# A change to a kernel

A Trainium2 kernel in raw Bass. Each change is traced through the code before it is run; then its result is given, and at the end why.

## The inputs

From the reference program:

~~~python
D_MODEL = 1024
BATCH = 1
SEQ = 256
DEPTH = 2
N_EVEN = (DEPTH + 1) // 2
N_ODD = DEPTH // 2
GLA_HEADS = 4
GLA_DK = 64
GLA_DV = 128
GLA_GATE_RANK = 16
GLA_GATE_TAU = 16.0
GLA_CHUNK = 64
DSA_HEADS = 4
DSA_HEAD_DIM = 128
IDX_HEADS = 8
IDX_DIM = 64
DSA_TOPK = 256
POOL_WINDOWS = (2, 4, 8, 16)
POOL_GROUPS = 4
POOL_CH = 128
SB_HEADS = 4
SB_HEAD_DIM = 128
BLOCK_Q = 128
ROPE_THETA = 10000.0
NORM_EPS = 1e-6
D_FF = ((8 * D_MODEL + 3 * 256 - 1) // (3 * 256)) * 256
AB_SPLITS = (GLA_HEADS * GLA_DK, GLA_HEADS * GLA_DK, GLA_HEADS * GLA_DV, GLA_GATE_RANK,
             GLA_HEADS * GLA_DV,
             DSA_HEADS * DSA_HEAD_DIM, DSA_HEADS * DSA_HEAD_DIM, DSA_HEADS * DSA_HEAD_DIM,
             IDX_HEADS * IDX_DIM, IDX_DIM, IDX_HEADS)
AB_IN = sum(AB_SPLITS)
D_MIX_AB = GLA_HEADS * GLA_DV + DSA_HEADS * DSA_HEAD_DIM
CD_SPLITS = (POOL_GROUPS * POOL_CH, SB_HEADS * SB_HEAD_DIM, SB_HEADS * SB_HEAD_DIM,
             SB_HEADS * SB_HEAD_DIM)
def setup_inputs(seed=0):
    out = dict(first_inputs(seed))
    for name, value in second_inputs(seed + 1).items():
        if name != "x":
            out[name + "_2"] = value
    return out
def setup_inputs(seed=0):
    import zlib
    import numpy as np
    out = dict(_drawn_inputs(seed))
    spreads = {}
    factors = {'gla_gate_b': 8.0,
     'dsa_q_norm': 5.413,
     'dsa_k_norm': 6.76,
     'sb_q_norm': 5.036,
     'sb_k_norm': 4.875,
     'lambda_q1_2': 6.035,
     'lambda_k1_2': 5.227,
     'lambda_q2_2': 2.91,
     'attn_subln_g_2': 4.968,
     'ffn_norm_g_2': 4.506,
     'final_norm_g_2': 2.716}
    for name, (base, spread) in spreads.items():
        noise = np.random.default_rng([zlib.crc32(name.encode()), seed]).standard_normal(out[name].shape)
        drawn = base * np.exp(spread * noise) if base else spread * noise
        out[name] = __import__('jax').numpy.asarray(drawn.astype(out[name].dtype))
    for name, factor in factors.items():
        out[name] = (out[name] * factor).astype(out[name].dtype)
    return out
~~~

## The kernel

This version passes the check below. Parts that the changes do not touch are left out, as marked.

~~~python
import math
import concourse.bass as bass
from concourse import mybir
from concourse.alu_op_type import AluOpType as ALU
F32 = mybir.dt.float32
I32 = mybir.dt.int32
ACT = mybir.ActivationFunctionType
AX = mybir.AxisListType.X
T = 256
M = 16
L = T + M
D = 1024
KC = D // 128
FF = 2816
EPS = 1e-6
RING = 5
SLOT = 4096
NBANK = 8
NEG = -1.0e30
OUT_OF_LIST = -3.0e30
E_N = 16
CAP = 2 * L // E_N
FE = 2048
GROUP = 3
MAGIC = 12582912.0
TILES = ((0, 128), (128, 128), (256, 16))
CONSTS = [
# ... lines 28 to 31 left out
VECS = [
# ... lines 33 to 36 left out
def offsets(table):
    at, out = 0, {}
    for name, n in table:
        out[name] = (at, n)
        at += n
    return out, at
COFF, CN = offsets(CONSTS)
VOFF, VN = offsets(VECS)
SMALL = 16 + 64 + 8 + 16
STOP = None
class Queue:
    def __init__(self, eng, sem):
        self.e, self.sem, self.n, self.seen = eng, sem, 0, {}
    def after(self, *toks):
        for t in toks:
            if t is None:
                continue
            if isinstance(t, list):
                self.after(*t)
                continue
            sem, v, key = t
            if self.seen.get(key, 0) < v:
                self.e.wait_ge(sem, v)
                self.seen[key] = v
        return self.e
    def done(self, ins):
        self.n += 1
        ins.then_inc(self.sem, 1)
        return (self.sem, self.n, id(self.sem))
    @property
    def last(self):
        return (self.sem, self.n, id(self.sem)) if self.n else None
def build(nc, A, out):
    sbt = nc.alloc_sbuf_tensor
    pe = Queue(nc.tensor, nc.alloc_semaphore("s_pe"))
    dv = Queue(nc.vector, nc.alloc_semaphore("s_dv"))
    ac = Queue(nc.scalar, nc.alloc_semaphore("s_ac"))
    po = Queue(nc.gpsimd, nc.alloc_semaphore("s_po"))
    sp = Queue(nc.sync, nc.alloc_semaphore("s_sp"))
    C = sbt("C", [128, CN], F32)
    VC = sbt("VC", [128, VN], F32)
    X = sbt("X", [128, KC, L], F32)
    H = sbt("H", [128, KC, L], F32)
    WS = sbt("WS", [128, KC, SMALL], F32)
    GUP = sbt("GUP", [17, 256], F32)
    POS = sbt("POS", [128, T], I32)
    MOD = sbt("MOD", [128, 2, 48], F32)
    SA = sbt("SA", [128, 4, 8], F32)
    CND = sbt("CND", [128, 8], F32)
    RS = sbt("RS", [128, 4, L], F32)
    RING_T = sbt("RING_T", [128, RING, SLOT], F32)
    SCN = 22400
    SCR = sbt("SCR", [128, SCN], F32)
    banks = [nc.alloc_psum_tensor(f"P{i}", [128, 512], F32) for i in range(NBANK)]
    def cc(name, a=0, b=None):
        o, n = COFF[name]
        return C[:, o + a:o + (n if b is None else b)]
    def vv(name, a=0, b=None):
        o, n = VOFF[name]
        return VC[:, o + a:o + (n if b is None else b)]
    dma_n = [0]
    def load(q, dst, src, *toks):
        dma_n[0] += 1
        sem = nc.alloc_semaphore(f"s_ld{dma_n[0]}")
        q.after(*toks).dma_start(dst, src).then_inc(sem, 16)
        return (sem, 16, id(sem))
    at = [0]
    def phase():
        at[0] = 0
        toks = [pe.last, dv.last, ac.last, po.last]
        for q in (pe, dv, ac, po):
            q.after(toks)
    def sc(*shape):
        n = math.prod(shape)
        a = SCR[:, at[0]:at[0] + n]
        at[0] += n
        assert at[0] <= SCN, at[0]
        if len(shape) == 1:
            return a
        return shaped(a, *shape)
    def shaped(a, *shape):
        names = "abcd"[:len(shape)]
        spec = f"p ({' '.join(names)}) -> p {' '.join(names)}"
        return a.rearrange(spec, **{c: s for c, s in zip(names[1:], shape[1:])})
# ... lines 121 to 123 left out
        def __init__(self):
            self.i = turn[0] % NBANK
            turn[0] += 1
            assert freed[self.i] is not None, f"bank {self.i} is held"
            pe.after(*freed[self.i])
            freed[self.i] = None
            self.t = banks[self.i]
        def v(self, *shape):
            n = math.prod(shape)
            a = self.t[:, 0:n]
            if len(shape) == 1:
                return a
            if len(shape) == 2:
                return a.rearrange("p (a b) -> p a b", b=shape[1])
            return a.rearrange("p (a b c) -> p a b c", b=shape[1], c=shape[2])
        def free(self, *toks):
            freed[self.i] = list(toks)
    slot_sem = [nc.alloc_semaphore(f"s_w{i}") for i in range(RING)]
# ... lines 142 to 161 left out
        def free(self, *toks):
            slot_free[self.i] = list(toks)
    def mm(o, lhsT, rhs, start, stop, **kw):
        return nc.tensor.matmul(o, lhsT, rhs, start=start, stop=stop, **kw)
    t_c = load(ac, C[:, :], A["consts"])
    t_v = load(ac, VC[:, :], A["vecs"])
    t_x = load(ac, X[:, :, :], A["xt"].rearrange("p (k t) -> p k t", k=KC))
# ... lines 169 to 173 left out
    ident, ones = cc("ident"), cc("ones")
    eps, one = cc("eps"), cc("one")
    def bc(ap, *shape):
        return ap.to_broadcast([128, *shape])
    def act(o, i, f, *toks, **kw):
        return ac.done(ac.after(*toks).activation(o, i, f, **kw))
    def tt(o, a, b, op, *toks):
        return dv.done(dv.after(*toks).tensor_tensor(o, a, b, op))
    def ts(o, a, s1, s2, op0, op1, *toks):
        if op1 is None:
            return dv.done(dv.after(*toks).tensor_scalar(o, a, s1, None, op0))
        return dv.done(dv.after(*toks).tensor_scalar(o, a, s1, s2, op0, op1))
    def stt(o, a, s, b, op0, op1, *toks):
        return dv.done(dv.after(*toks).scalar_tensor_tensor(out=o, in0=a, scalar=s, in1=b, op0=op0, op1=op1))
    def ptt(o, a, b, op, *toks):
        return po.done(po.after(*toks).tensor_tensor(o, a, b, op))
    def rstd(r, ps, n, t_ps, bank, work):
        v, a = work
        t3 = ts(v, ps, 1.0 / n, EPS, ALU.mult, ALU.add, t_ps)
        bank.free(t3)
        t1 = act(a, v, ACT.Ln, t3)
        t2 = act(a, a, ACT.Exp, t1, scale=-0.5)
        t4 = tt(r, a, a, ALU.mult, t2)
        t5 = stt(v, v, -0.5, r, ALU.mult, ALU.mult, t3, t4)
        return stt(r, v, 1.5, a, ALU.add, ALU.mult, t5)
    sq_t = SCR[:, SCN - KC * L:SCN].rearrange("p (k t) -> p k t", k=KC)
    def norm(c0, scale, shift, t_in, dst):
# ... lines 201 to 211 left out
        toks = []
# ... lines 213 to 218 left out
        return toks
    def proj_fm(wap, t_w, h, t_h, nchunk, n, use, j0=0):
        for j in range(nchunk):
            b = Bank()
            pe.after(t_w)
            for k in range(KC):
                pe.after(t_h[k])
                ins = mm(b.t[:, 0:n], wap[:, k, j * 128:(j + 1) * 128], h[:, k, :], k == 0, k == KC - 1)
            use(j0 + j, b.t[:, 0:n], pe.done(ins), b)
    def win(src, c, n):
        return src.rearrange("(k p) n -> p k n", p=128)[:, :, c:c + n]
    t_cond = act(CND[:, :], vv("c"), ACT.Silu)
# ... lines 231 to 245 left out
    def adjusted(layer, part):
        o = SA[:, 2 * layer + part, :]
        w = vv("ffn_norm" if part else "mix_norm", layer * 8, layer * 8 + 8)
        s = MOD[:, layer, 24 * part + 8:24 * part + 16]
        return o, MOD[:, layer, 24 * part:24 * part + 8], stt(o, s, 1.0, w, ALU.add, ALU.mult, mod_tok[layer])
    def gate_cols(layer, part):
        return MOD[:, layer, 24 * part + 16:24 * part + 24]
    def out_proj(wd, mix, t_mix, n, c0, gate, t_g):
        toks = []
        for i in range(2):
            w = Weights(win(wd, i * 512, 512), SLOT)
            def use(j, ps, t, b):
                xs = X[:, j, c0:L]
                if gate is None:
                    t = tt(xs, ps, xs, ALU.add, t)
                else:
                    t = stt(xs, ps, gate[:, j:j + 1], xs, ALU.mult, ALU.add, t, t_g)
                b.free(t)
                toks.append(t)
# ... lines 265 to 267 left out
    HX = H[:, :, M:L]
    for i in range(4):
        ada(0, i)
    def token_major(wap, t_w, h, t_h, n, dst, tiles):
        toks = []
        for i, (r, m) in enumerate(tiles):
            b = Bank()
            pe.after(t_w)
            for k in range(KC):
                pe.after(t_h[k])
                ins = mm(b.t[0:m, 0:n], h[:, k, r:r + m], wap[:, k, 0:n], k == 0, k == KC - 1)
            t = act(dst[0:m, i, :], b.t[0:m, 0:n], ACT.Copy, pe.done(ins))
            b.free(t)
            toks.append(t)
        return toks
    def head_norm(src, n4, n, t_src, r, work, sqb):
        step = (512 // n) * n
        tot = n4 * n
        t_sq = act(sqb, src, ACT.Square, t_src, dv.last, pe.last)
        tok = None
        for a in range(0, tot, step):
            e = min(a + step, tot)
            b = Bank()
            pe.after(t_sq)
            t = pe.done(mm(b.t[:, 0:e - a], ones, sqb[:, a:e], True, True))
            tok = rstd(r[:, a:e], b.t[:, 0:e - a], 128, t, b, (work[0][:, a:e], work[1][:, a:e]))
        return tok
# ... lines 295 to 313 left out
    def ab_mixer():
# ... lines 315 to 317 left out
        t_h = norm(M, sA, sB, t_x, H)
        h = HX
        MIX = sc(KC, T)
        TR = sc(4, 2 * T)
        COS, SIN = sc(2, T), sc(2, T)
# ... lines 323 to 360 left out
        for half in range(2):
# ... lines 362 to 364 left out
        IK = sc(1, T)
# ... lines 366 to 372 left out
        IW = sc(2, 8)
# ... lines 374 to 381 left out
        t1 = act(gt, b.t[:, :], ACT.Abs, t)
        t2 = ts(ga, b.t[:, :], 0.0, None, ALU.min, None, t1)
        b.free(t1, t2)
        t1 = act(gt, gt, ACT.Exp, t1, scale=-1.0)
        t1 = act(gt, gt, ACT.Ln, t1, bias=one)
        t_ga = tt(ga, ga, gt, ALU.subtract, t1, t2)
        IQ = sc(4, T)
        w = Weights(win(w_in, 3088, 512), SLOT)
        toks_iq = []
        def use_iq(j, ps, t, b):
            t = act(IQ[:, j, :], ps, ACT.Copy, t)
            b.free(t)
            toks_iq.append(t)
# ... lines 395 to 397 left out
        GQ, GK = sc(2, T), sc(2, T)
        w = Weights(win(w_in, 0, 512), SLOT)
        t_qk = []
        def use_qk(j, ps, t, b):
            o = GQ[:, j, :] if j < 2 else GK[:, j - 2, :]
            t = act(o, ps, ACT.Copy, t, scale=0.125 if j < 2 else 1.0)
            b.free(t)
            t_qk.append(t)
# ... lines 406 to 414 left out
        BT = sc(8, 64)
# ... lines 416 to 419 left out
        t1 = tt(E1, BT, bc(BT[:, :, 31:32], 8, 64), ALU.subtract, t_b)
        t3 = tt(E3, bc(BT[:, :, 63:64], 8, 64), BT, ALU.subtract, t_b)
        t2 = act(E2, E1, ACT.Exp, t1, scale=-1.0)
        t1 = act(E1, E1, ACT.Exp, t2)
# ... lines 424 to 428 left out
        QE, KE, KD, QD = sc(8, 64), sc(8, 64), sc(8, 64), sc(8, 64)
# ... lines 430 to 434 left out
        V = sc(2, 512)
# ... lines 436 to 439 left out
        AT = sc(2, 4, 128)
        t_z = po.done(po.e.memset(AT.rearrange("p a b c -> p (a b c)"), 0.0))
# ... lines 442 to 464 left out
        KDT = sc(2, 256)
        t_kdt = act(KDT.rearrange("p a b -> p (a b)"), b.t[:, :], ACT.Copy, t)
        b.free(t_kdt)
        S = sc(3, 2, 128)
# ... lines 469 to 486 left out
        OT = sc(4, T)
# ... lines 488 to 509 left out
        IQR = shaped(TR.rearrange("p a b -> p (a b)")[:, 1024:2048], 4, T)
        t_iq = rope(IQR, IQ, cc("rot64"), c64, s64, 4, T, [toks_iq, t_sin, t_cos, pe.last],
                    R4.rearrange("p (a b) -> p a b", b=T))
        IKR = sc(1, T)
# ... lines 514 to 517 left out
        BIAS = []
        for i in range(2):
            nk = 128 * (i + 1)
            accs = TR[:, 0, i * 128:i * 128 + nk]
            RL = R1.rearrange("p (a b) -> p a b", b=256) if i == 0 else R2.rearrange("p (a b) -> p a b", b=256)
# ... lines 523 to 557 left out
            t = ts(accs, accs, -2.0e30, NEG, ALU.is_gt, ALU.mult, t)
            t = tt(accs[:, nk - 128:nk], accs[:, nk - 128:nk], cc("cmask", 128, 256), ALU.add, t)
            BIAS.append((accs, t))
        def again(a, *shape):
            return shaped(SCR[:, a:a + math.prod(shape)], *shape)
        def heads(c, wname, at0):
            w = Weights(win(w_in, c, 512), SLOT)
            Q = again(at0, 4, T)
            tk_ = []
            def use(j, ps, t, b):
                t = act(Q[:, j, :], ps, ACT.Copy, t)
                b.free(t)
                tk_.append(t)
            proj_fm(w.ap, w.tok, h, t_h, 4, T, use)
            w.free(pe.last)
            Qf = Q.rearrange("p a b -> p (a b)")
# ... lines 574 to 578 left out
        KA, t_k = heads(2064, "dsa_k", late1 + 1024)
        w = Weights(win(w_in, 2576, 512), SLOT)
        VA = again(late2, 2, 512)
        t_va = token_major(w.ap, w.tok, h, t_h, 512, VA, TILES[:2])
        w.free(pe.last)
        w = Weights(win(w_in, 1040, 512), SLOT)
        toks_m = []
        SG = R2.rearrange("p (a b) -> p a b", b=T)
        def use_gr(j, ps, t, b):
            t = act(SG[:, j, :], ps, ACT.Silu, t, t_k)
            b.free(t)
            toks_m.append(ptt(MIX[:, j, :], OT[:, j, :], SG[:, j, :], ALU.mult, t, t_gn))
        proj_fm(w.ap, w.tok, h, t_h, 4, T, use_gr)
        w.free(pe.last)
        for i in range(4, 12):
            ada(0, i)
        pe.after(t_q, t_k)
        PT = R1.rearrange("p (a b) -> p a b", b=128)
        for i in range(2):
            nk = 128 * (i + 1)
            LG = again(late2 + 1024, 4, nk) if i == 0 else again(late3, 4, nk)
# ... lines 600 to 603 left out
            for a in range(0, 4, per):
                b = Bank()
                for hd in range(a, a + per):
                    ins = mm(b.t[:, (hd - a) * nk:(hd - a + 1) * nk], QA[:, hd, i * 128:(i + 1) * 128],
                             KA[:, hd, 0:nk], True, True)
                t = pe.done(ins)
                for hd in range(a, a + per):
                    t1 = stt(LG[:, hd, :], b.t[:, (hd - a) * nk:(hd - a + 1) * nk], 128.0 ** -0.5, bias,
                             ALU.mult, ALU.add, t, t_bias)
                b.free(t1)
            t = dv.done(dv.after(t1).tensor_reduce(mx, LG, AX, ALU.max, negate=True))
            for hd in range(4):
                t1 = act(LG[:, hd, :], LG[:, hd, :], ACT.Exp, t, bias=mx[:, hd:hd + 1], accum_out=sm[:, hd:hd + 1])
            t = dv.done(dv.after(t1).reciprocal(sm, sm))
            for hd in range(4):
                t = ts(LG[:, hd, :], LG[:, hd, :], sm[:, hd:hd + 1], None, ALU.mult, None, t1, t)
            pe.after(t)
            tp = []
            for s in range(i + 1):
                b = Bank()
                pv = b.v(4, 128)
                for hd in range(4):
                    ins = nc.tensor.transpose(pv[:, hd, :], LG[:, hd, s * 128:(s + 1) * 128], ident)
                t = pe.done(ins)
                t = act(PT[:, 4 * s:4 * s + 4, :], pv, ACT.Copy, t, pe_pv if i else None)
                b.free(t)
                tp.append(t)
# ... lines 631 to 636 left out
            pe_pv = t = pe.done(ins)
            t = act(MIX[:, 4:8, i * 128:(i + 1) * 128], b.v(4, 128), ACT.Copy, t)
            b.free(t)
            toks_m.append(t)
        return out_proj(A["ab_w_out"], MIX, [toks_m] * KC, T, M, gate_cols(0, 0), mod_tok[0])
    def ffn(layer, t_x, extra):
        sA, sB, t_a = adjusted(layer, 1)
        ac.after(t_a)
        t_h = norm(M, sA, sB, t_x, H)
        h = HX
        w1 = A["ffn_w1"][layer].rearrange("(k p) (u f) -> p k u f", p=128, u=2)
        w2 = A["ffn_w2"][layer].rearrange("(k p) n -> p k n", p=128)
        HID = sc(22, T)
        SG = sc(4, T)
        t_hid = []
        for i in range(11):
            if extra:
                ada(1, extra.pop(0))
            ws = Weights2(w1, i)
            for j in range(2):
                b = Bank()
                f = 2 * i + j
                pe.after(ws.tok)
                for u in range(2):
                    for k in range(KC):
                        pe.after(t_h[k])
                        ins = mm(b.t[:, u * T:(u + 1) * T], ws.ap[:, k, u, j * 128:(j + 1) * 128], h[:, k, :],
                                 k == 0, k == KC - 1)
                t = pe.done(ins)
                t1 = act(SG[:, f % 4, :], b.t[:, 0:T], ACT.Silu, t, t_hid[f - 4] if f >= 4 else None)
                t2 = tt(HID[:, f, :], b.t[:, T:2 * T], SG[:, f % 4, :], ALU.mult, t1)
                b.free(t2)
                t_hid.append(t2)
            ws.free(pe.last)
        bb = [Bank() for _ in range(4)]
        for k0 in range(0, 22, 4):
            kn = min(4, 22 - k0)
            w = Weights(w2[:, k0:k0 + kn, :], kn * 1024)
            pe.after(w.tok)
            for n in range(8):
                for k in range(k0, k0 + kn):
                    pe.after(t_hid[k])
                    ins = mm(bb[n // 2].t[:, (n % 2) * T:(n % 2 + 1) * T], w.ap[:, k - k0, n * 128:(n + 1) * 128],
                             HID[:, k, :], k == 0 and n % 2 == 0, k == 21, skip_group_check=True)
                if k0 + kn == 22 and n % 2:
                    t = pe.done(ins)
                    for m in (n - 1, n):
                        xs = X[:, m, M:L]
                        t = stt(xs, bb[n // 2].t[:, (m % 2) * T:(m % 2 + 1) * T], gate_cols(layer, 1)[:, m:m + 1], xs,
                                ALU.mult, ALU.add, t, mod_tok[layer])
                    bb[n // 2].free(t)
            w.free(pe.done(ins) if k0 + kn < 22 else pe.last)
        return [t]
    class Weights2(Weights):
        def __init__(self, w1, i):
            self.i = wn[0] % RING
# ... lines 693 to 699 left out
            used[self.i] += 32
            self.tok = (sem, used[self.i], id(sem))
            wn[0] += 1
            self.ap = dst
    def cd_mixer(t_x):
        w_in = A["cd_w_in"]
        sA, sB, t_a = adjusted(1, 0)
        ac.after(t_a)
        t_h = norm(M, sA, sB, t_x, H)
        h = HX
        MIX = sc(KC, T)
        PW = sc(4, 128)
        t_pw = load(sp, PW, A["pool_w"].rearrange("g c d -> c g d"), dv.last, pe.last, ac.last)
        R1, R2, R3, R4 = sc(1024), sc(1024), sc(1024), sc(1024)
        def heads(c, wname):
            w = Weights(win(w_in, c, 512), SLOT)
            Q = sc(4, T)
            tk_ = []
            def use(j, ps, t, b):
                t = act(Q[:, j, :], ps, ACT.Copy, t)
                b.free(t)
                tk_.append(t)
            proj_fm(w.ap, w.tok, h, t_h, 4, T, use)
            w.free(pe.last)
            Qf = Q.rearrange("p a b -> p (a b)")
# ... lines 725 to 727 left out
        K, t_k = heads(1024, "sb_k")
        w = Weights(win(w_in, 1536, 512), SLOT)
        V = sc(2, 512)
        t_v_ = token_major(w.ap, w.tok, h, t_h, 512, V, TILES[:2])
        w.free(pe.last)
        Z, LB, AB = sc(4, 384), sc(4, 384), sc(4, 384)
# ... lines 734 to 736 left out
        for hd in range(4):
            b = Bank()
            mm(b.t[:, 0:256], K[:, hd, 0:128], Q[:, hd, :], True, True)
            t = pe.done(mm(b.t[:, 256:384], K[:, hd, 128:256], Q[:, hd, 128:256], True, True))
            t1 = act(Z[:, hd, :], b.t[:, 0:384], ACT.Copy, t, scale=128.0 ** -0.5)
            t2 = act(AB[:, hd, :], b.t[:, 0:384], ACT.Abs, t, scale=128.0 ** -0.5)
            b.free(t2)
            t2 = act(AB[:, hd, :], AB[:, hd, :], ACT.Exp, t2, scale=-1.0)
            t2 = act(AB[:, hd, :], AB[:, hd, :], ACT.Ln, t2, bias=one)
            t3 = stt(LB[:, hd, :], Z[:, hd, :], 0.0, AB[:, hd, :], ALU.min, ALU.subtract, t1, t2)
            t4 = tt(Z[:, hd, :], LB[:, hd, :], Z[:, hd, :], ALU.subtract, t3)
            for a in (0, 256):
                t5 = tt(Z[:, hd, a:a + 128], Z[:, hd, a:a + 128], smask, ALU.mult, t4)
            t_l.append(t5)
        t_w = []
        for hd in range(4):
            b = Bank()
            pe.after(t_l[hd])
            mm(b.t[:, 0:256], cc("after"), Z[:, hd, 0:256], True, False, skip_group_check=True)
            mm(b.t[:, 128:256], ones, Z[:, hd, 256:384], False, True, skip_group_check=True)
            t = pe.done(mm(b.t[:, 256:384], cc("after"), Z[:, hd, 256:384], True, True))
            t = tt(LB[:, hd, :], b.t[:, 0:384], LB[:, hd, :], ALU.add, t)
            b.free(t)
            t = act(LB[:, hd, :], LB[:, hd, :], ACT.Exp, t)
            for a in (0, 256):
                t1 = ptt(LB[:, hd, a:a + 128], LB[:, hd, a:a + 128], smask, ALU.mult, t)
            t_w.append(t1)
        w = Weights(win(w_in, 0, 512), SLOT)
        U, WA = sc(4, L), sc(4, L)
        t_u = []
        t_z = po.done(po.e.memset(U[:, :, 0:M], 0.0))
        def use_u(j, ps, t, b):
            t = act(U[:, j, M:L], ps, ACT.Copy, t)
            b.free(t)
            t_u.append(t)
        proj_fm(w.ap, w.tok, h, t_h, 4, T, use_u)
        w.free(pe.last)
        WB = WA
        prev, t = U, [t_u, t_z]
        bufs = [WA, sc(4, L), sc(4, L), sc(4, L)]
        t_z = [po.done(po.e.memset(x[:, :, 0:M], 0.0)) for x in bufs]
        for g in range(4):
            nx = bufs[g]
            s = 1 << g
            t = tt(nx[:, g:4, M:L], prev[:, g:4, M:L], prev[:, g:4, M - s:L - s], ALU.add, t, t_z)
            prev = nx
        rc = cc("rcnt").rearrange("p (g t) -> p g t", g=4)
        for g in range(4):
            t = tt(bufs[g][:, g, M:L], bufs[g][:, g, M:L], rc[:, g, :], ALU.mult, t)
            t = tt(bufs[g][:, g, M:L], bufs[g][:, g, M:L], U[:, g, M:L], ALU.subtract, t)
        toks_m = []
        pe.after(t, t_pw)
        for g in range(4):
            b = Bank()
            t = pe.done(mm(b.t[:, 0:T], PW[:, g, :], bufs[g][:, g, M:L], True, True))
            t = act(MIX[:, g, :], b.t[:, 0:T], ACT.Copy, t, scale=vv("pool_scale", g, g + 1))
            b.free(t)
            toks_m.append(t)
        pe.after(*t_v_)
        for hd in range(4):
            b = Bank()
            pe.after(t_w[hd])
            mm(b.t[:, 0:T], V[:, 0, hd * 128:(hd + 1) * 128], LB[:, hd, 0:256], True, False, skip_group_check=True)
            t = pe.done(mm(b.t[:, 128:T], V[:, 1, hd * 128:(hd + 1) * 128], LB[:, hd, 256:384], False, True,
                           skip_group_check=True))
            t = act(MIX[:, 4 + hd, :], b.t[:, 0:T], ACT.Copy, t)
            b.free(t)
            toks_m.append(t)
        return out_proj(A["cd_w_out"], MIX, [toks_m] * KC, T, M, gate_cols(1, 0), mod_tok[1])
    def diff_mixer(t_x):
        w_in = A["w_in_2"]
        t_h = norm(0, vv("mix2"), None, t_x, H)
        MIX = sc(KC, L)
        LM = sc(4)
        t = tt(LM[:, 0:1], vv("lam", 0, 1), vv("lam", 1, 2), ALU.mult)
        t = tt(LM[:, 1:2], vv("lam", 2, 3), vv("lam", 3, 4), ALU.mult, t)
        b = Bank()
        pe.after(t)
        t = pe.done(mm(b.t[:, 0:2], ones, LM[:, 0:2], True, True))
        t = act(LM[:, 2:4], b.t[:, 0:2], ACT.Exp, t)
        b.free(t)
        t_lam = stt(LM[:, 0:1], LM[:, 2:3], 0.8 - 0.6 * math.exp(0.0), LM[:, 3:4], ALU.add, ALU.subtract, t)
        TMP = sc(4, L)
        def heads(c):
            w = Weights(win(w_in, c, 512), SLOT)
            Q, QR = sc(4, L), sc(4, L)
            tk_ = []
            def use(j, ps, t, b):
                t = act(Q[:, j, :], ps, ACT.Copy, t)
                b.free(t)
                tk_.append(t)
            proj_fm(w.ap, w.tok, H, t_h, 4, L, use)
            w.free(pe.last)
            cos = cc("cos2").rearrange("p (a b) -> p a b", a=1)
            sin = cc("sin2").rearrange("p (a b) -> p a b", a=1)
            return QR, rope(QR, Q, cc("rot64"), bc(cos, 4, L), bc(sin, 4, L), 4, L, [tk_, dv.last], TMP)
        Q, t_q = heads(0)
        K, t_k = heads(512)
        w = Weights(win(w_in, 1024, 512), SLOT)
        V = sc(3, 512)
        t_v_ = token_major(w.ap, w.tok, H, t_h, 512, V, TILES)
        w.free(pe.last)
        P0, P1 = sc(3, L), sc(3, L)
        mx, sm = sc(3, 2), sc(3, 2)
        AT = sc(2, 3, L)
        OT = sc(4, L)
        t_o = []
        t_tr = None
        t_pv = [None, None]
        pe.after(t_q, t_k)
        for hd in range(4):
            tps = []
            for i, (r, m) in enumerate(TILES):
                bb = [Bank(), Bank()]
                for z in range(2):
                    ins = mm(bb[z].t[0:m, 0:L], Q[64 * z:64 * z + 64, hd, r:r + m], K[64 * z:64 * z + 64, hd, :],
                             True, True)
                t = pe.done(ins)
                for z in range(2):
                    tm = dv.done(dv.after(t, t_tr).tensor_reduce(mx[0:m, i, z:z + 1], bb[z].t[0:m, 0:L], AX, ALU.max,
                                                                 negate=True))
                tm = ts(mx[0:m, i, :], mx[0:m, i, :], 0.125, None, ALU.mult, None, tm)
                for z in range(2):
                    te = act((P0, P1)[z][0:m, i, :], bb[z].t[0:m, 0:L], ACT.Exp, tm, t_tr, scale=0.125,
                             bias=mx[0:m, i, z:z + 1], accum_out=sm[0:m, i, z:z + 1])
                    bb[z].free(te)
                t = dv.done(dv.after(te).reciprocal(sm[0:m, i, :], sm[0:m, i, :]))
                t = tt(sm[0:m, i, 1:2], sm[0:m, i, 1:2], LM[0:m, 0:1], ALU.mult, t, t_lam)
                t = ts(P1[0:m, i, :], P1[0:m, i, :], sm[0:m, i, 1:2], None, ALU.mult, None, te, t)
                tps.append(stt(P0[0:m, i, :], P0[0:m, i, :], sm[0:m, i, 0:1], P1[0:m, i, :], ALU.mult,
                               ALU.subtract, t))
            at_ = AT[:, hd % 2]
            tas = []
            for s, (kr, km) in enumerate(TILES):
                b = Bank()
                for i, (r, m) in enumerate(TILES):
                    pe.after(tps[i])
                    ins = nc.tensor.transpose(b.t[0:km, r:r + m], P0[0:m, i, kr:kr + km], ident[0:m, 0:m])
                t = t_tr = pe.done(ins)
                t = act(at_[0:km, s, :], b.t[0:km, 0:L], ACT.Copy, t, t_pv[hd % 2])
                b.free(t)
                tas.append(t)
            b = Bank()
            pe.after(*tas, *t_v_)
            for s, (kr, km) in enumerate(TILES):
                ins = mm(b.t[:, 0:L], V[0:km, s, hd * 128:(hd + 1) * 128], at_[0:km, s, :], s == 0, s == 2)
            t = t_pv[hd % 2] = pe.done(ins)
            t = act(OT[:, hd, :], b.t[:, 0:L], ACT.Copy, t)
            b.free(t)
            t_o.append(t)
# ... lines 887 to 889 left out
        t = ts(OTf, OTf, vv("subln"), 1.0 - (0.8 - 0.6 * math.exp(0.0)), ALU.mult, ALU.mult, t_o)
        t_m = tt(MIX[:, 0:4, :].rearrange("p a b -> p (a b)"), OTf, R1, ALU.mult, t_r, t)
        CX, U = Q, sc(4, L + 2)
        t_z = po.done(po.e.memset(U[:, :, :], 0.0))
        w = Weights(win(w_in, 1536, 512), SLOT)
        tcx = []
        def use_cx(j, ps, t, b):
            t = act(CX[:, j, :], ps, ACT.Copy, t, t_r)
            b.free(t)
            tcx.append(t)
        proj_fm(w.ap, w.tok, H, t_h, 4, L, use_cx)
        w.free(pe.last)
        w = Weights(win(w_in, 2560, 512), SLOT)
        tu = []
        def use_cc(j, ps, t, b):
            t = tt(U[:, j, 1:L + 1], ps, CX[:, j, :], ALU.mult, t, tcx[j], t_z)
            b.free(t)
            tu.append(t)
        proj_fm(w.ap, w.tok, H, t_h, 4, L, use_cc)
        w.free(pe.last)
        cv = vv("conv").rearrange("p (j c) -> p j c", c=4)
        CV = K
        tcv = []
        for j in range(4):
            t = ts(CV[:, j, :], U[:, j, 0:L], cv[:, 0, j:j + 1], None, ALU.mult, None, tu[j])
            t = stt(CV[:, j, :], U[:, j, 1:L + 1], cv[:, 1, j:j + 1], CV[:, j, :], ALU.mult, ALU.add, t)
            t = stt(CV[:, j, :], U[:, j, 2:L + 2], cv[:, 2, j:j + 1], CV[:, j, :], ALU.mult, ALU.add, t)
            tcv.append(t)
        w = Weights(win(w_in, 2048, 512), SLOT)
        toks_m = [t_m]
        def use_cb(j, ps, t, b):
            t = tt(MIX[:, 4 + j, :], ps, CV[:, j, :], ALU.mult, t, tcv[j])
            b.free(t)
            toks_m.append(t)
        proj_fm(w.ap, w.tok, H, t_h, 4, L, use_cb)
        w.free(pe.last)
        return out_proj(A["w_out_2"], MIX, [toks_m] * KC, L, 0, None, None)
    def experts(t_x):
        t_h = norm(0, vv("ffn2"), None, t_x, H)
        b = Bank()
        rv = b.v(3, 16)
        for i, (r, m) in enumerate(TILES):
            for k in range(KC):
                pe.after(t_h[k])
                ins = mm(rv[0:m, i, :], H[:, k, r:r + m], WS[:, k, 88:104], k == 0, k == KC - 1)
        t = pe.done(ins)
        AFF, MSK, SV = sc(3, 16), sc(3, 16), sc(3, 16)
        mx, sm = sc(3), sc(3)
        t_af = []
        for i, (r, m) in enumerate(TILES):
            t1 = dv.done(dv.after(t).tensor_reduce(mx[0:m, i:i + 1], rv[0:m, i, :], AX, ALU.max, negate=True))
        for i, (r, m) in enumerate(TILES):
            t2 = act(AFF[0:m, i, :], rv[0:m, i, :], ACT.Exp, t1, bias=mx[0:m, i:i + 1], accum_out=sm[0:m, i:i + 1])
            t3 = dv.done(dv.after(t2).reciprocal(sm[0:m, i:i + 1], sm[0:m, i:i + 1]))
            t_af.append(ts(AFF[0:m, i, :], AFF[0:m, i, :], sm[0:m, i:i + 1], None, ALU.mult, None, t3))
        b.free(t2)
        FT = sc(3, D)
        t_ft = []
        for i, (r, m) in enumerate(TILES):
            for half in range(2):
                b = Bank()
                for k in range(4):
                    ins = nc.tensor.transpose(b.t[0:m, k * 128:(k + 1) * 128], H[:, half * 4 + k, r:r + m], ident)
                t = pe.done(ins)
                t = act(FT[0:m, i, half * 512:half * 512 + 512], b.t[0:m, :], ACT.Copy, t)
                b.free(t)
                t_ft.append(t)
        WK = sc(6 + L)
        t_z = po.done(po.e.memset(WK[0:16, 0:6], 2.0))
        b = Bank()
        for i, (r, m) in enumerate(TILES):
            pe.after(t_af[i])
            ins = nc.tensor.transpose(b.t[0:16, r:r + m], AFF[0:m, i, :], ident[0:m, 0:m])
        t = pe.done(ins)
        t = act(WK[0:16, 6:6 + L], b.t[0:16, 0:L], ACT.Copy, t)
        b.free(t)
        m8 = sc(8)
        t = [t, t_z]
        for _ in range(5):
            t = dv.done(dv.after(t).max(m8[0:16, :], WK[0:16, :]))
            t = dv.done(dv.after(t).match_replace(WK[0:16, :], m8[0:16, :], WK[0:16, :], -1.0))
        b = Bank()
        pe.after(t)
        for i, (r, m) in enumerate(TILES):
            ins = nc.tensor.transpose(b.v(3, 16)[0:m, i, :], WK[0:16, 6 + r:6 + r + m], ident[0:16, 0:16])
        t = pe.done(ins)
        tm = []
        for i, (r, m) in enumerate(TILES):
            tm.append(ts(MSK[0:m, i, :], b.v(3, 16)[0:m, i, :], 0.0, None, ALU.is_lt, None, t))
        b.free(tm[-1])
        b = Bank()
        pe.after(*tm)
        for i, (r, m) in enumerate(TILES):
            for s in range(i + 1):
                km = TILES[s][1]
                lt = cc("before")[0:km, 0:m] if s == i else ones[0:km, 0:m]
                ins = mm(b.v(3, 16)[0:m, i, :], lt, MSK[0:km, s, :], s == 0, s == i)
        t = pe.done(ins)
        OH, OG = sc(3, E_N * CAP), sc(3, E_N * CAP)
        t_oh, t_og = [], []
        for i, (r, m) in enumerate(TILES):
            ts1 = stt(SV[0:m, i, :], b.v(3, 16)[0:m, i, :], 1.0, MSK[0:m, i, :], ALU.add, ALU.mult, t)
            o = OH[0:m, i, :].rearrange("p (e s) -> p e s", s=CAP)
            io = cc("iota")[0:m, :].rearrange("p (a s) -> p a s", a=1).to_broadcast([m, E_N, CAP])
            sv = SV[0:m, i, :].rearrange("p (e a) -> p e a", a=1).to_broadcast([m, E_N, CAP])
            af = AFF[0:m, i, :].rearrange("p (e a) -> p e a", a=1).to_broadcast([m, E_N, CAP])
            t1 = tt(o, io, sv, ALU.is_equal, ts1)
            t_oh.append(t1)
            t_og.append(ptt(OG[0:m, i, :].rearrange("p (e s) -> p e s", s=CAP), o, af, ALU.mult, t1))
        b.free(ts1)
        XG = sc(KC, E_N * CAP)
        hw = E_N * CAP // 2
        t_xg = [[], []]
        pe.after(*t_ft)
        def gather(half):
            for k in range(KC):
                b = Bank()
                for i, (r, m) in enumerate(TILES):
                    pe.after(t_oh[i])
                    ins = mm(b.t[:, 0:hw], FT[0:m, i, k * 128:(k + 1) * 128], OH[0:m, i, half * hw:(half + 1) * hw],
                             i == 0, i == 2)
                t = pe.done(ins)
                t = act(XG[:, k, half * hw:(half + 1) * hw], b.t[:, 0:hw], ACT.Copy, t) if k % 2 else \
                    dv.done(dv.after(t).tensor_copy(XG[:, k, half * hw:(half + 1) * hw], b.t[:, 0:hw]))
                b.free(t)
                t_xg[half].append(t)
        gather(0)
        gather(1)
        OT_ = [(g * GROUP * CAP, min(GROUP, E_N - g * GROUP) * CAP) for g in range(6)]
        OGT = sc(6, L)
        t_ogt = []
        for g, (a, n) in enumerate(OT_):
            b = Bank()
            for i, (r, m) in enumerate(TILES):
                pe.after(t_og[i])
                ins = nc.tensor.transpose(b.t[0:n, r:r + m], OG[0:m, i, a:a + n], ident[0:m, 0:m])
            t = act(OGT[0:n, g, :], b.t[0:n, 0:L], ACT.Copy, pe.done(ins))
            b.free(t)
            t_ogt.append(t)
        YT = sc(KC, GROUP * CAP)
        Y = sc(D)
        HD = H[:, :, :].rearrange("p a b -> p (a b)")[:, 0:2 * 16 * CAP].rearrange("p (z f s) -> p z f s", z=2, s=CAP)
        SGt = H[:, :, :].rearrange("p a b -> p (a b)")[:, 2 * 16 * CAP:2 * 16 * CAP + 8 * CAP] \
            .rearrange("p (z f) -> p z f", z=2)
        t_hd = [None, None]
        t_mul = [[None], [None]]
        t_cmb = t_x
        t_tr = None
        t_y = None
        t_cp = []
        gate_all = [t_h, pe.last]
        for e in range(E_N):
            g, ge = e // GROUP, e % GROUP
            hd = HD[:, e % 2]
            t_hid = []
            for i in range(4):
                wg = Weights(win(A["w_gate_2"][e], i * 512, 512), SLOT)
                wu = Weights(win(A["w_up_2"][e], i * 512, 512), SLOT)
                b = Bank()
                for u, w in enumerate((wg, wu)):
                    pe.after(w.tok, *t_xg[e // 8])
                    for j in range(4):
                        for k in range(KC):
                            o = (u * 4 + j) * CAP
                            ins = mm(b.t[:, o:o + CAP], w.ap[:, k, j * 128:(j + 1) * 128],
                                     XG[:, k, e * CAP:(e + 1) * CAP], k == 0, k == KC - 1)
                    w.free(pe.done(ins))
                t = pe.last
                t1 = act(SGt[:, i % 2, :], b.t[:, 0:4 * CAP], ACT.Silu, t, gate_all, t_mul[i % 2])
                t2 = tt(hd[:, 4 * i:4 * i + 4, :].rearrange("p a b -> p (a b)"), b.t[:, 4 * CAP:8 * CAP],
                        SGt[:, i % 2, :], ALU.mult, t1, t_hd[e % 2])
                t_mul[i % 2] = t2
                b.free(t2)
                t_hid.append(t2)
            b = Bank()
            for i in range(4):
                w = Weights(A["w_down_2"][e].rearrange("(k p) n -> p k n", p=128)[:, 4 * i:4 * i + 4, :], SLOT)
                pe.after(w.tok, t_hid[i])
                for n in range(8):
                    for k in range(4):
                        ins = mm(b.t[:, n * CAP:(n + 1) * CAP], w.ap[:, k, n * 128:(n + 1) * 128], hd[:, 4 * i + k, :],
                                 i == 0 and n == 0 and k == 0, i == 3 and k == 3, skip_group_check=True)
                w.free(pe.done(ins))
            t_hd[e % 2] = pe.last
            t = act(YT[:, :, ge * CAP:(ge + 1) * CAP], b.v(8, CAP), ACT.Copy, pe.last, t_tr)
            b.free(t)
            t_cp.append(t)
            if ge == GROUP - 1 or e == E_N - 1:
                n_s = OT_[g][1]
                pe.after(*t_cp)
                t_cp = []
                ty = []
                for half in range(2):
                    b = Bank()
                    for k in range(4):
                        ins = nc.tensor.transpose(b.t[0:n_s, k * 128:(k + 1) * 128], YT[:, half * 4 + k, 0:n_s], ident)
                    t_tr = pe.done(ins)
                    t = act(Y[0:n_s, half * 512:half * 512 + 512], b.t[0:n_s, :], ACT.Copy, t_tr, t_y)
                    b.free(t)
                    ty.append(t)
                pe.after(*ty, t_ogt[g])
                for k in range(KC):
                    b = Bank()
                    t_y = pe.done(mm(b.t[:, 0:L], Y[0:n_s, k * 128:(k + 1) * 128], OGT[0:n_s, g, :], True, True))
                    t = tt(X[:, k, :], b.t[:, 0:L], X[:, k, :], ALU.add, t_y, t_cmb)
                    b.free(t)
                t_cmb = [t]
        return t_cmb
    def finish(t, src):
        sem = nc.alloc_semaphore("s_out")
        sp.after(*t).dma_start(out.rearrange("p (k t) -> p k t", k=KC), src[:, :, M:L]).then_inc(sem, 16)
        nc.sync.wait_ge(sem, 16)
    stages = [
        lambda t: ab_mixer(),
        lambda t: ffn(0, t, list(range(12))),
        lambda t: cd_mixer(t),
        lambda t: ffn(1, t, []),
        lambda t: diff_mixer(t),
        lambda t: experts(t),
    ]
    t = None
    for i, s in enumerate(stages):
        if STOP == i:
            return finish(t, X)
        phase()
        t = s(t)
        if i == 1 and len(mod_tok[1]) < 12:
            for j in range(len(mod_tok[1]), 12):
                ada(1, j)
        print(i, "scratch", at[0]) if STOP is not None else None
    if STOP == 6:
        return finish(t, X)
    phase()
    t = norm(0, vv("fin"), None, t, H)
    finish(t, H)
def constants():
    import numpy as np
    f = np.float32
    p = np.arange(128)
    c = {}
    c["ident"] = np.eye(128, dtype=f)
    c["ones"] = np.ones((128, 128), f)
    def rot(n):
        m = np.zeros((128, 128), f)
        h = n // 2
        for d in range(128):
            o = d - d % n
            if d % n < h:
                m[o + d % n + h, d] = -1.0
            else:
                m[o + d % n - h, d] = 1.0
        return m
    c["rot128"], c["rot64"] = rot(128), rot(64)
    same = (p[:, None] // 64) == (p[None, :] // 64)
# ... lines 1144 to 1160 left out
    c["cos2"], c["sin2"] = np.cos(ang).astype(f), np.sin(ang).astype(f)
    c["iota"] = np.broadcast_to(np.arange(1, CAP + 1, dtype=f), (128, CAP))
    return np.ascontiguousarray(np.concatenate([c[n] for n, _ in CONSTS], 1))
def kernel(**inputs):
# ... lines 1165 to 1168 left out
    def cols(a):
        return a.reshape(-1, 128).T
    def fmajor(a):
        return a.reshape(a.shape[0], KC, 128).transpose(2, 1, 0)
    xt = np.concatenate([fmajor(g["meta_tokens_2"]), fmajor(g["x"][0])], 2).reshape(128, KC * L)
    lam = np.zeros((128, 4), np.float32)
    for i, n in enumerate(("lambda_q1_2", "lambda_k1_2", "lambda_q2_2", "lambda_k2_2")):
        lam[:64, i] = g[n][0]
    v = {
# ... lines 1178 to 1185 left out
    arrays = {
# ... lines 1187 to 1193 left out
        "cd_w_out": g["cd_w_out"][0], "pool_w": g["pool_w"][0], "ffn_w1": g["ffn_w1"], "ffn_w2": g["ffn_w2"],
        "w_in_2": g["w_in_2"][0], "w_out_2": g["w_out_2"][0], "w_gate_2": g["w_gate_2"][0],
        "w_up_2": g["w_up_2"][0], "w_down_2": g["w_down_2"][0],
    }
    nc = _bacc.Bacc("TRN2", target_bir_lowering=False, num_devices=1)
    maps, args = {}, {}
    for name, a in arrays.items():
        a = np.ascontiguousarray(a)
        maps[f"in_{name}"] = a
        args[name] = nc.dram_tensor(f"in_{name}", a.shape, mybir.dt.from_np(a.dtype), kind="ExternalInput").ap()
    out = nc.dram_tensor("out_0", (128, KC * T), F32, kind="ExternalOutput").ap()
# ... lines 1205 to 1209 left out
~~~

## The check

Each version is built for the chip and then run in the instruction-level simulator with its race detector on. The run must end, and the outputs must be finite and agree with the reference within bounds. A version can fail by a data race, a semaphore race, a deadlock, NaN or inf, wrong values, a read of memory that it has not written, or a refusal by the build. The simulator fills memory that was never written with NaN and refuses most reads of bytes that still belong to an earlier tile.

## Change 1, to the kernel above

~~~diff
--- before.py
+++ after.py
@@ -985,7 +985,8 @@
                 lt = cc("before")[0:km, 0:m] if s == i else ones[0:km, 0:m]
                 ins = mm(b.v(3, 16)[0:m, i, :], lt, MSK[0:km, s, :], s == 0, s == i)
         t = pe.done(ins)
-        OH, OG = sc(3, E_N * CAP), sc(3, E_N * CAP)
+        OH, OG = sc(3, E_N * CAP), sc(3, E_N * 64)
+        t_z = po.done(po.after(po.last).memset(OG.rearrange("p a b -> p (a b)"), 0.0))
         t_oh, t_og = [], []
         for i, (r, m) in enumerate(TILES):
             ts1 = stt(SV[0:m, i, :], b.v(3, 16)[0:m, i, :], 1.0, MSK[0:m, i, :], ALU.add, ALU.mult, t)
@@ -995,7 +996,7 @@
             af = AFF[0:m, i, :].rearrange("p (e a) -> p e a", a=1).to_broadcast([m, E_N, CAP])
             t1 = tt(o, io, sv, ALU.is_equal, ts1)
             t_oh.append(t1)
-            t_og.append(ptt(OG[0:m, i, :].rearrange("p (e s) -> p e s", s=CAP), o, af, ALU.mult, t1))
+            t_og.append(ptt(OG[0:m, i, :].rearrange("p (e s) -> p e s", s=64)[:, :, 0:CAP], o, af, ALU.mult, t1, t_z))
         b.free(ts1)
         XG = sc(KC, E_N * CAP)
         hw = E_N * CAP // 2
@@ -1013,88 +1014,111 @@
                     dv.done(dv.after(t).tensor_copy(XG[:, k, half * hw:(half + 1) * hw], b.t[:, 0:hw]))
                 b.free(t)
                 t_xg[half].append(t)
-        gather(0)
-        gather(1)
-        OT_ = [(g * GROUP * CAP, min(GROUP, E_N - g * GROUP) * CAP) for g in range(6)]
-        OGT = sc(6, L)
+        NP = 64 + CAP
+        OGT = sc(8, L)
         t_ogt = []
-        for g, (a, n) in enumerate(OT_):
+        def back_map(g):
             b = Bank()
             for i, (r, m) in enumerate(TILES):
                 pe.after(t_og[i])
-                ins = nc.tensor.transpose(b.t[0:n, r:r + m], OG[0:m, i, a:a + n], ident[0:m, 0:m])
-            t = act(OGT[0:n, g, :], b.t[0:n, 0:L], ACT.Copy, pe.done(ins))
+                ins = nc.tensor.transpose(b.t[0:NP, r:r + m], OG[0:m, i, g * 128:g * 128 + NP], ident[0:m, 0:m])
+            t = act(OGT[0:NP, g, :], b.t[0:NP, 0:L], ACT.Copy, pe.done(ins))
             b.free(t)
             t_ogt.append(t)
-        YT = sc(KC, GROUP * CAP)
-        Y = sc(D)
-        HD = H[:, :, :].rearrange("p a b -> p (a b)")[:, 0:2 * 16 * CAP].rearrange("p (z f s) -> p z f s", z=2, s=CAP)
-        SGt = H[:, :, :].rearrange("p a b -> p (a b)")[:, 2 * 16 * CAP:2 * 16 * CAP + 8 * CAP] \
-            .rearrange("p (z f) -> p z f", z=2)
-        t_hd = [None, None]
-        t_mul = [[None], [None]]
-        t_cmb = t_x
-        t_tr = None
-        t_y = None
-        t_cp = []
-        gate_all = [t_h, pe.last]
+        Y = sc(2, D)
+        t_yz = po.done(po.after(po.last).memset(Y[32:64, :, :], 0.0))
+        HT = sc(2, 512)
+        SG = sc(2, 512)
+        HD = sc(2, 16, CAP)
+        state = {"ht": [None, None], "hd": [None, None], "y": [None, None], "sg": [None, None], "x": t_x, "n": 0}
+        hcopy = {}
+        def gate_up(e, i):
+            wg = Weights(win(A["w_gate_2"][e], i * 512, 512), SLOT)
+            wu = Weights(win(A["w_up_2"][e], i * 512, 512), SLOT)
+            b = Bank()
+            pe.after(wg.tok, wu.tok, *t_xg[e // 8])
+            for k in range(KC):
+                xs = XG[:, k, e * CAP:(e + 1) * CAP]
+                mm(b.t[0:CAP, :], xs, wg.ap[:, k, :], k == 0, k == KC - 1)
+                ins = mm(b.t[64:64 + CAP, :], xs, wu.ap[:, k, :], k == 0, k == KC - 1)
+            t = pe.done(ins)
+            wg.free(t)
+            wu.free(t)
+            z = i % 2
+            t1 = act(SG[0:CAP, z, :], b.t[0:CAP, :], ACT.Silu, t, state["sg"][z])
+            t2 = tt(HT[0:CAP, z, :], b.t[64:64 + CAP, :], SG[0:CAP, z, :], ALU.mult, t1, state["ht"][z])
+            state["sg"][z] = t2
+            b.free(t2)
+            return t2
+        def turn_hidden(e, i, t_h2):
+            b = Bank()
+            pe.after(t_h2)
+            z = i % 2
+            for j in range(4):
+                ins = nc.tensor.transpose(b.t[:, j * CAP:(j + 1) * CAP], HT[0:CAP, z, j * 128:(j + 1) * 128],
+                                          ident[0:CAP, 0:CAP])
+            t = pe.done(ins)
+            state["ht"][z] = t
+            t = dv.done(dv.after(t, state["hd"][e % 2]).tensor_copy(HD[:, e % 2, 4 * i:4 * i + 4, :],
+                                                                    b.v(4, CAP)))
+            b.free(t)
+            hcopy[(e, i)] = t
+        def down(e, i, b):
+            w = Weights(A["w_down_2"][e].rearrange("(k p) n -> p k n", p=128)[:, 4 * i:4 * i + 4, :], SLOT)
+            pe.after(w.tok, hcopy[(e, i)])
+            for k in range(4):
+                hs = HD[:, e % 2, 4 * i + k, :]
+                first, end = i == 0 and k == 0, i == 3 and k == 3
+                mm(b.t[0:CAP, :], hs, w.ap[:, k, 0:512], first, end)
+                ins = mm(b.t[64:64 + CAP, :], hs, w.ap[:, k, 512:1024], first, end)
+            w.free(pe.done(ins))
+        def take_y(e, b):
+            z, r = (e // 2) % 2, 64 * (e % 2)
+            state["hd"][e % 2] = pe.last
+            t = act(Y[r:r + CAP, z, 0:512], b.t[0:CAP, :], ACT.Copy, pe.last, state["y"][z], t_yz)
+            t = act(Y[r:r + CAP, z, 512:1024], b.t[64:64 + CAP, :], ACT.Copy, t)
+            b.free(t)
+            return t
+        def combine(g, toks):
+            z = g % 2
+            pe.after(*toks, t_ogt[g])
+            for k in range(KC):
+                b = Bank()
+                t_y = pe.done(mm(b.t[:, 0:L], Y[0:NP, z, k * 128:(k + 1) * 128], OGT[0:NP, g, :], True, True))
+                t = tt(X[:, k, :], b.t[:, 0:L], X[:, k, :], ALU.add, t_y, state["x"])
+                b.free(t)
+            state["y"][z] = t_y
+            state["x"] = t
+        gather(0)
+        ys = []
+        pend = None
         for e in range(E_N):
-            g, ge = e // GROUP, e % GROUP
-            hd = HD[:, e % 2]
-            t_hid = []
-            for i in range(4):
-                wg = Weights(win(A["w_gate_2"][e], i * 512, 512), SLOT)
-                wu = Weights(win(A["w_up_2"][e], i * 512, 512), SLOT)
-                b = Bank()
-                for u, w in enumerate((wg, wu)):
-                    pe.after(w.tok, *t_xg[e // 8])
-                    for j in range(4):
-                        for k in range(KC):
-                            o = (u * 4 + j) * CAP
-                            ins = mm(b.t[:, o:o + CAP], w.ap[:, k, j * 128:(j + 1) * 128],
-                                     XG[:, k, e * CAP:(e + 1) * CAP], k == 0, k == KC - 1)
-                    w.free(pe.done(ins))
-                t = pe.last
-                t1 = act(SGt[:, i % 2, :], b.t[:, 0:4 * CAP], ACT.Silu, t, gate_all, t_mul[i % 2])
-                t2 = tt(hd[:, 4 * i:4 * i + 4, :].rearrange("p a b -> p (a b)"), b.t[:, 4 * CAP:8 * CAP],
-                        SGt[:, i % 2, :], ALU.mult, t1, t_hd[e % 2])
-                t_mul[i % 2] = t2
-                b.free(t2)
-                t_hid.append(t2)
-            b = Bank()
-            for i in range(4):
-                w = Weights(A["w_down_2"][e].rearrange("(k p) n -> p k n", p=128)[:, 4 * i:4 * i + 4, :], SLOT)
-                pe.after(w.tok, t_hid[i])
-                for n in range(8):
-                    for k in range(4):
-                        ins = mm(b.t[:, n * CAP:(n + 1) * CAP], w.ap[:, k, n * 128:(n + 1) * 128], hd[:, 4 * i + k, :],
-                                 i == 0 and n == 0 and k == 0, i == 3 and k == 3, skip_group_check=True)
-                w.free(pe.done(ins))
-            t_hd[e % 2] = pe.last
-            t = act(YT[:, :, ge * CAP:(ge + 1) * CAP], b.v(8, CAP), ACT.Copy, pe.last, t_tr)
-            b.free(t)
-            t_cp.append(t)
-            if ge == GROUP - 1 or e == E_N - 1:
-                n_s = OT_[g][1]
-                pe.after(*t_cp)
-                t_cp = []
-                ty = []
-                for half in range(2):
-                    b = Bank()
-                    for k in range(4):
-                        ins = nc.tensor.transpose(b.t[0:n_s, k * 128:(k + 1) * 128], YT[:, half * 4 + k, 0:n_s], ident)
-                    t_tr = pe.done(ins)
-                    t = act(Y[0:n_s, half * 512:half * 512 + 512], b.t[0:n_s, :], ACT.Copy, t_tr, t_y)
-                    b.free(t)
-                    ty.append(t)
-                pe.after(*ty, t_ogt[g])
-                for k in range(KC):
-                    b = Bank()
-                    t_y = pe.done(mm(b.t[:, 0:L], Y[0:n_s, k * 128:(k + 1) * 128], OGT[0:n_s, g, :], True, True))
-                    t = tt(X[:, k, :], b.t[:, 0:L], X[:, k, :], ALU.add, t_y, t_cmb)
-                    b.free(t)
-                t_cmb = [t]
-        return t_cmb
+            t0 = gate_up(e, 0)
+            if e == 0:
+                gather(1)
+            if 1 <= e <= 4:
+                back_map(2 * e - 2)
+                back_map(2 * e - 1)
+            if pend:
+                combine(*pend)
+                pend = None
+            t1 = gate_up(e, 1)
+            turn_hidden(e, 0, t0)
+            t0 = gate_up(e, 2)
+            turn_hidden(e, 1, t1)
+            t1 = gate_up(e, 3)
+            turn_hidden(e, 2, t0)
+            b = Bank()
+            down(e, 0, b)
+            turn_hidden(e, 3, t1)
+            for i in range(1, 4):
+                down(e, i, b)
+            ys.append(take_y(e, b))
+            if e % 2:
+                pend = (e // 2, ys)
+                ys = []
+        combine(*pend)
+        return [state["x"]]
     def finish(t, src):
         sem = nc.alloc_semaphore("s_out")
         sp.after(*t).dma_start(out.rearrange("p (k t) -> p k t", k=KC), src[:, :, M:L]).then_inc(sem, 16)
~~~

### Trace

1. The diff, hunk by hunk.
 - `OG` grows to `sc(3, E_N * 64)` and gets a GpSimd memset, `t_z`. `ptt` now writes `[:, :, 0:CAP]` of a 64-wide slot.
 - `OT_`, `YT`, the old `Y` and the `H`-backed `HD` and `SGt` go. `NP = 64 + CAP`, `OGT = sc(8, L)`, and `back_map(g)` replaces the transposing loop.
 - New scratch: `Y`, `HT`, `SG`, `HD`, plus a memset of `Y[32:64]`.
 - New functions: `gate_up`, `turn_hidden`, `down`, `take_y`, `combine`. They touch PSUM banks at partitions 0 and 64, ring slots and X.
 - New expert loop with delayed turns, `gather(1)` and `back_map` moved into it, and a last `combine`.

2. Sizes. CAP = 2*272//16 = 34, so NP = 98. Scratch in floats: AFF, MSK, SV 144; mx, sm 6; FT 3072; WK 278; m8 8; OH 1632; OG 3072; XG 4352; OGT 2176; Y 2048; HT 1024; SG 1024; HD 1088. The sum is 19924. The limit is 22400. `sq_t` starts at 22400 - 2176 = 20224, above 19924, so even the norm's square buffer is not overlapped. In bytes, 79696 against 80896, a gap of 1200.

3. Does OG hold written bytes everywhere that is read? `memset(OG.rearrange("p a b -> p (a b)"), 0.0)` covers all 3072 columns. Each `ptt(..., t1, t_z)` waits for it. `back_map(g)` reads columns g*128 to g*128+98: for g=0, 0 to 97; g=3, 384 to 481; g=7, 896 to 993, inside 1024. Columns 0-33 are expert 2g, 34-63 zeros, 64-97 expert 2g+1. `pe.after(t_og[i])` waits for a multiply that itself started after the memset completed. Reusing the name `t_z` does no harm, because the WK token was already placed in `t = [t, t_z]` and consumed.

4. OGT. The three transposes fill columns 0-127, 128-255 and 256-271 of `b.t[0:98]`, and the copy takes 0:272. Back maps run at e=1 (g 0,1), e=2 (2,3), e=3 (4,5), e=4 (6,7). `combine(0)` runs at e=2, `combine(1)` at e=4, `combine(6)` at e=14, `combine(7)` after the loop. Each `t_ogt[g]` exists by then.

5. Y rows. `combine` reads `Y[0:98, z]`. Even experts write rows 0-33, odd ones 64-97; rows 34-63 come only from `memset(Y[32:64, :, :], 0.0)`. Rows 32 and 33 are written by both the memset and ScalarE: `take_y` passes `t_yz`, so the copy comes second, and the PE waits on those copies. No row of 0-97 is unwritten. A 34-partition range starting at 64 stays within 128, and the 32-row memset starts at 32.

6. Could the earlier phase still hold these addresses when GpSimd clears them? `phase()` makes all four compute queues wait for `pe.last, dv.last, ac.last, po.last` before `experts`. The bytes of OG and Y have no other name in this phase. Closed.

7. PSUM groups in `gate_up`. The output is `b.t[0:CAP, :]` and `b.t[64:64 + CAP, :]`, 512 fp32 columns, exactly one bank. The two groups interleave: start at rows 0, start at rows 64, then k=1 to 7 on each. Does the second start clear the first group's bits? The Trainium skill's PSUM page says the clear covers the bank times the 32-partition quadrants written. Rows 0-33 round to quadrants 0 and 1; rows 64-97 to quadrants 2 and 3. They are disjoint, so both sums survive. `down` has the same layout over 16 steps. Both outputs contract over 128 rows, so they are column tiles of one row position; output partition 64 is a legal column start. How the group check treats such pairs is not printed; the written quadrants give it nothing to object to.

8. Operand legality. `tt(HT[0:CAP, z, :], b.t[64:64 + CAP, :], SG[0:CAP, z, :], ...)` has one PSUM and one SBUF input. The vector engine page's quadrant hazard needs two SBUF tensor inputs, so it does not arise. `take_y` moves rows 0 to 64 and 64 to 0 through ScalarE with quadrant-aligned starts. GpSimd touches only SBUF.

9. Meaning of indices. gate_up gives [slot, 512 hidden]. `turn_hidden` transposes four 128-column pieces into columns j*34 of a bank, and copies `b.v(4, CAP)` to `HD[:, e % 2, 4i:4i+4, :]`. `down` uses row block 4i+k of `w_down_2`, the same hidden block. Output columns 0:512 and 512:1024 go to the matching halves of Y. The combine contracts slots against gated OG, giving X[:, k, token]. The product is silu(gate) times up, as before.

10. Reuse of SG and HT. For e=0: g0 (z=0), g1 (z=1), T0 sets `state["ht"][0]`, g2 writes HT[0] waiting for it, T1 sets ht[1], g3 waits for it, T2, T3. At e=1, g0 waits for T2 and g1 for T3. SG[z] is rewritten after `state["sg"][z]`, the multiply two steps back. For e=15 the same tokens apply. The `t0`/`t1` rotation matches: T0 gets g0's token, T1 g1's, T2 g2's, T3 g3's.

11. Reuse of HD and Y. `take_y(e)` sets `state["hd"][e % 2]` to the last down matmul; the copy at e+2 waits for it. Y[z] for pair 2 is first written at the end of e=4; `combine(0)`, run at e=2, set `state["y"][0]`. Pair 3 at e=6 follows `combine(1)` at e=4. The final pair 7 is combined after e=15's copies through `*toks`.

12. XG and the moved gather. `gather(0)` fills columns 0-271 for experts 0-7, and gate_up(0,0) waits on `t_xg[0]`. `gather(1)` is issued after that and writes 272-543. Expert 8 uses 272-305 and waits on the full `t_xg[1]` list. No early reader of the second half exists.

13. Banks. One Bank is held across `down(e,0..3)`, with a single other allocation for `turn_hidden(e, 3)`. Eight-way rotation never returns to the held one. `combine` allocates and frees eight in turn with no bank held. `gate_up` frees after the multiply, which itself follows ScalarE's read, so no two engines read the bank together; `take_y` frees after its second copy.

14. Can the delayed order deadlock? PE order is g0, g1, T0, g2, T1, g3, T2, d0, T3, d1..d3. VectorE order is m0, m1, c0, m2, c1, m3, c2, c3. T1 needs m1; m2 needs g2, issued before T1; c1 needs T1; d0 needs c0. All printed waits take tokens of instructions emitted earlier, so no cycle forms. Weights ring: gate and up slots are freed inside `gate_up`, down slots inside `down`, in the same 12-per-expert order as before. The base `Weights.__init__` is left out; its callers still free every slot before another five are requested.

15. X and removed waits. `state["x"]` starts as the `t_x` list and then is the last VectorE token; each later combine waits for it. The old `gate_all` protected H from being overwritten; H is no longer written here. The return value `[state["x"]]` keeps the list form that `norm` received.

16. Weighing. No fault was found. The riskiest new access is the interleaved pair of accumulation groups in one bank, closed by the disjoint quadrants of `b.t[0:CAP, :]` and `b.t[64:64 + CAP, :]`. Next comes the read of Y's gap rows, closed by the memset and `t_yz`. The forecast is a pass, with a small remainder for the unprinted matmul group check.

Verdict before the run: it passes the check (chance of passing: 88 in 100).

### Result

The version passed the check.

## Why change 1 passed

A near version failed with a data race:

~~~text
RaceCondition: Serialization hazard (Pool instruction with Q7 core 2 writing SBUF partitions 32-47 then Pool instruction with Q7 core 0 writing SBUF partitions 32-47): the earlier instruction is Pool instruction #61 and engine Pool is only synchronized with Pool instructions through #59 when the current instruction issues; two Q7 cores both reading, or both writing, the same 16 SBUF partitions at the same time can corrupt data and hang the Pool engine (seen on trn2 hardware). Make the Pool engine wait for the earlier instruction's completion before it issues the current one.
Earlier instruction:
[cut]
~~~

From that version to this one:

~~~diff
--- before.py
+++ after.py
@@ -987,5 +987,5 @@
         t = pe.done(ins)
         OH, OG = sc(3, E_N * CAP), sc(3, E_N * 64)
-        t_z = po.done(po.e.memset(OG.rearrange("p a b -> p (a b)"), 0.0))
+        t_z = po.done(po.after(po.last).memset(OG.rearrange("p a b -> p (a b)"), 0.0))
         t_oh, t_og = [], []
         for i, (r, m) in enumerate(TILES):
@@ -1027,5 +1027,5 @@
             t_ogt.append(t)
         Y = sc(2, D)
-        t_yz = po.done(po.e.memset(Y[32:64, :, :], 0.0))
+        t_yz = po.done(po.after(po.last).memset(Y[32:64, :, :], 0.0))
         HT = sc(2, 512)
         SG = sc(2, 512)
~~~

The riskiest new access is a Pool instruction that starts at partition 32. `Y[32:64, :, :]` is cleared right after the three `ptt` writes into `OG`, which all start at partition 0. Q7 cores are counted from the operand's start partition, so in the memset core 0 writes partitions 32-47. In a full 128-row `ptt`, core 2 writes those partitions. The bytes of `OG` and `Y` are disjoint, so no data dependency asks for a wait. Pool issue order does not hold one core back for another.

The near version used `po.e.memset` here, with no wait. Its message names core 2 and then core 0, both writing partitions 32-47, with Pool synchronized only through #59 and the earlier instruction #61. That is likely the `i = 1` `ptt` (128 rows) against the `Y` memset. #59 is then likely the `OG` memset, on which `ptt` waits through `t_z`.

`po.after(po.last)` waits for the count left by the third `ptt`, which needs every earlier Pool increment. The rule comes from the message; the Trainium skill's GPSIMD page supports it by saying that consecutive Pool instructions are not a barrier between cores.

On a chip. No chip run of this version is shown, and a pass in the simulator leaves that open.

The trace in hindsight. The forecast was right. The trace did not test the risk that this change had to meet. Step 5 ordered the memset only against the later ScalarE copies, through `t_yz`, and step 6 asked only about earlier phases. Neither compared the memset's start partition with the `ptt` writes just before it on Pool, and `po.after(po.last)` is never discussed. The reasons for passing therefore leave the Q7 core overlap open. The recounted scratch total of 19924 floats holds. Step 7 left the unprinted matmul group check open; the pass settles that for the build and simulator only. Step 14 touched the left-out base `Weights.__init__` and did not rest the verdict on it.

To carry over. When a change adds a Pool instruction whose operand starts at a partition other than that of the Pool instructions before it, map each Q7 core from each start partition, and look for a completion wait wherever two cores meet the same 16 partitions, even if the bytes are disjoint.
